# Reworked decode of the first head of prompt block 0 in the expert search: both index halves in one pass, gate softmax moved later

A Trainium2 kernel in raw Bass, reviewed for correctness before it was run.

## The reference

~~~python
import math, functools
import jax, jax.numpy as jnp
from jax import lax
import numpy as np
D_MODEL = 1024
BATCH = 1
SEQ = 512
DEPTH = 1
DEC_BATCH = 1
DEC_SEQ = 64
PAST_LEN = 1024
CHUNK = 64
Q_BLOCK = 128
FOX_HEADS = D_MODEL // 128
FOX_DH = 64
DIFF_HEADS = D_MODEL // 256
DIFF_DH = 64
FOX_W = FOX_HEADS * FOX_DH
DIFF_W = DIFF_HEADS * 2 * DIFF_DH
MIX_W = FOX_W + DIFF_W
IN_W = 3 * FOX_W + FOX_HEADS + 3 * DIFF_W
REL_BUCKETS = 32
REL_MAX_DIST = 128
PEER_HEADS = 8
PEER_KEYS = 128
PEER_EXPERTS = PEER_KEYS * PEER_KEYS
PEER_QDIM = 256
PEER_TOPK = 16
PEER_BLOCK = 128
LN_EPS = 1e-5
NEG_INF = -1e30
DEEP_ALPHA = (2 * DEPTH) ** 0.25
DEEP_BETA = (8 * DEPTH) ** -0.25
kernel_name = "hybrid_fox_diffattn_peer_stream_step"
def _layer_norm(x, g, b):
    xf = x.astype(jnp.float32)
    mu = jnp.mean(xf, -1, keepdims=True)
    var = jnp.mean(jnp.square(xf - mu), -1, keepdims=True)
    return ((xf - mu) * lax.rsqrt(var + LN_EPS) * g.astype(jnp.float32) + b.astype(jnp.float32)).astype(x.dtype)
def _rms_norm(x, g):
    xf = x.astype(jnp.float32)
    return (xf * lax.rsqrt(jnp.mean(jnp.square(xf), -1, keepdims=True) + LN_EPS) * g.astype(jnp.float32)).astype(x.dtype)
def _rel_bucket(rel):
    half = REL_BUCKETS // 2
    max_exact = half // 2
    ret = jnp.where(rel > 0, half, 0)
    n = jnp.abs(rel)
    nf = jnp.maximum(n, 1).astype(jnp.float32)
    large = max_exact + (jnp.log(nf / max_exact) / math.log(REL_MAX_DIST / max_exact) * (half - max_exact)).astype(jnp.int32)
    large = jnp.minimum(large, half - 1)
    return ret + jnp.where(n < max_exact, n, large)
def _sweep(block_fn, n_q):
    qblk = min(Q_BLOCK, n_q)
    nblk = n_q // qblk
    out = lax.map(lambda i: block_fn(i * qblk, qblk), jnp.arange(nblk))
    out = jnp.moveaxis(out, 0, 1)
    return out.reshape(out.shape[0], n_q, *out.shape[3:])
def _fox_attend(q, k, v, d_q, d_k, q_off):
    pos_k = jnp.arange(k.shape[1])
    d_qT = jnp.swapaxes(d_q, 1, 2)
    d_kT = jnp.swapaxes(d_k, 1, 2)
    scale = FOX_DH ** -0.5
    def block(s, qblk):
        qb = lax.dynamic_slice_in_dim(q, s, qblk, 1)
        dqb = lax.dynamic_slice_in_dim(d_qT, s, qblk, 2)
        pos_q = q_off + s + jnp.arange(qblk)
        logits = jnp.einsum('bqhd,bkhd->bhqk', qb, k, preferred_element_type=jnp.float32) * scale
        logits = logits + (dqb[..., :, None] - d_kT[..., None, :])
        mask = pos_k[None, :] <= pos_q[:, None]
        p = jax.nn.softmax(jnp.where(mask, logits, NEG_INF), axis=-1)
        return jnp.einsum('bhqk,bkhd->bqhd', p.astype(v.dtype), v)
    return _sweep(block, q.shape[1])
def _diff_attend(q1, q2, k1, k2, v, lam, rel_table, q_off):
    pos_k = jnp.arange(k1.shape[1])
    scale = DIFF_DH ** -0.5
    def block(s, qblk):
        pos_q = q_off + s + jnp.arange(qblk)
        bias = jnp.moveaxis(rel_table[_rel_bucket(pos_k[None, :] - pos_q[:, None])], -1, 0).astype(jnp.float32)
        mask = (pos_k[None, :] // CHUNK) <= (pos_q[:, None] // CHUNK)
        def probs(qx, kx):
            qb = lax.dynamic_slice_in_dim(qx, s, qblk, 1)
            lg = jnp.einsum('bqhd,bkhd->bhqk', qb, kx, preferred_element_type=jnp.float32) * scale + bias
            return jax.nn.softmax(jnp.where(mask, lg, NEG_INF), axis=-1)
        w = probs(q1, k1) - lam * probs(q2, k2)
        return jnp.einsum('bhqk,bkhe->bqhe', w.astype(v.dtype), v)
    return _sweep(block, q1.shape[1])
def _token_mixers(x, past, layer_idx, w_in, b_f, lam_q1, lam_k1, lam_q2, lam_k2, subln_g, w_out, rel_table):
    B, T, _ = x.shape
    h = x @ w_in
    cuts = [FOX_W, 2 * FOX_W, 3 * FOX_W, 3 * FOX_W + FOX_HEADS,
            3 * FOX_W + FOX_HEADS + DIFF_W, 3 * FOX_W + FOX_HEADS + 2 * DIFF_W]
    fq, fk, fv, fg, dq, dk, dv = jnp.split(h, cuts, axis=-1)
    fq = fq.reshape(B, T, FOX_HEADS, FOX_DH)
    fk = fk.reshape(B, T, FOX_HEADS, FOX_DH)
    fv = fv.reshape(B, T, FOX_HEADS, FOX_DH)
    logf = jax.nn.log_sigmoid(fg.astype(jnp.float32) + b_f.astype(jnp.float32))
    dq = dq.reshape(B, T, DIFF_HEADS, 2, DIFF_DH)
    dk = dk.reshape(B, T, DIFF_HEADS, 2 * DIFF_DH)
    dv = dv.reshape(B, T, DIFF_HEADS, 2 * DIFF_DH)
    if past is None:
        fk_all, fv_all, logf_all, dk_all, dv_all = fk, fv, logf, dk, dv
    else:
        c_fk, c_fv, c_lf, c_dk, c_dv = past
        fk_all = jnp.concatenate([c_fk, fk], axis=1)
        fv_all = jnp.concatenate([c_fv, fv], axis=1)
        logf_all = jnp.concatenate([c_lf.astype(jnp.float32), logf], axis=1)
        dk_all = jnp.concatenate([c_dk, dk], axis=1)
        dv_all = jnp.concatenate([c_dv, dv], axis=1)
    P = fk_all.shape[1] - T
    d_cum = jnp.cumsum(logf_all, axis=1)
    fox = _fox_attend(fq, fk_all, fv_all, d_cum[:, P:], d_cum, P)
    lam_init = 0.8 - 0.6 * math.exp(-0.3 * layer_idx)
    lam = (jnp.exp(jnp.sum(lam_q1.astype(jnp.float32) * lam_k1.astype(jnp.float32)))
           - jnp.exp(jnp.sum(lam_q2.astype(jnp.float32) * lam_k2.astype(jnp.float32))) + lam_init)
    dk_all = dk_all.reshape(dk_all.shape[0], dk_all.shape[1], DIFF_HEADS, 2, DIFF_DH)
    diff = _diff_attend(dq[..., 0, :], dq[..., 1, :], dk_all[..., 0, :], dk_all[..., 1, :], dv_all, lam, rel_table, P)
    diff = _rms_norm(diff, subln_g) * (1.0 - lam_init)
    mixed = jnp.concatenate([fox.reshape(B, T, FOX_W), diff.reshape(B, T, DIFF_W)], axis=-1)
    return mixed @ w_out, (fk, fv, logf, dk, dv)
def _peer(x, w_pq, sub_keys, u_tab, v_tab):
    B, T, D = x.shape
    n = B * T
    pad = (-n) % PEER_BLOCK
    xb = jnp.pad(x.reshape(n, D), ((0, pad), (0, 0))).reshape(-1, PEER_BLOCK, D)
    def block(xs):
        q = (xs @ w_pq).reshape(PEER_BLOCK, PEER_HEADS, 2, PEER_QDIM // 2)
        sc = jnp.einsum('thpd,hpnd->thpn', q, sub_keys, preferred_element_type=jnp.float32)
        s, i = lax.top_k(sc, PEER_TOPK)
        cand = (s[:, :, 0, :, None] + s[:, :, 1, None, :]).reshape(PEER_BLOCK, PEER_HEADS, PEER_TOPK * PEER_TOPK)
        cidx = (i[:, :, 0, :, None] * PEER_KEYS + i[:, :, 1, None, :]).reshape(PEER_BLOCK, PEER_HEADS, PEER_TOPK * PEER_TOPK)
        top, sel = lax.top_k(cand, PEER_TOPK)
        eidx = jnp.take_along_axis(cidx, sel, axis=-1)
        g = jax.nn.softmax(top, axis=-1)
        hid = jnp.einsum('td,thkd->thk', xs, u_tab[eidx])
        a = (g * jax.nn.gelu(hid.astype(jnp.float32), approximate=False)).astype(xs.dtype)
        return jnp.einsum('thk,thkd->td', a, v_tab[eidx])
    y = lax.map(block, xb).reshape(-1, D)[:n]
    return y.reshape(B, T, D)
def _trunk(x, past, w_in, b_f, lam_q1, lam_k1, lam_q2, lam_k2, subln_g, w_out, rel_bias,
           ln1_g, ln1_b, ln2_g, ln2_b, peer_wq, peer_subkeys, peer_u, peer_v):
    rows = []
    for l in range(DEPTH):
        past_l = None if past is None else tuple(c[l] for c in past)
        attn, new = _token_mixers(x, past_l, l, w_in[l], b_f[l], lam_q1[l], lam_k1[l], lam_q2[l], lam_k2[l],
                                  subln_g[l], w_out[l], rel_bias)
        x = _layer_norm(DEEP_ALPHA * x + attn, ln1_g[l], ln1_b[l])
        x = _layer_norm(DEEP_ALPHA * x + _peer(x, peer_wq[l], peer_subkeys[l], peer_u[l], peer_v[l]), ln2_g[l], ln2_b[l])
        rows.append(new)
    stacked = [jnp.stack(r, axis=0) for r in zip(*rows)]
    return x, stacked
def setup_inputs(seed: int = 0) -> dict:
    key = jax.random.key(seed)
    ks = jax.random.split(key, 32)
    f32 = jnp.float32
    nrm = lambda k, shape, s=1.0: jax.random.normal(k, shape, f32) * s
    col_scale = jnp.concatenate([
        jnp.ones((2 * FOX_W,), f32), jnp.full((FOX_W,), DEEP_BETA, f32),
        jnp.ones((FOX_HEADS + 2 * DIFF_W,), f32), jnp.full((DIFF_W,), DEEP_BETA, f32)])
    return {
        "x_prompt": nrm(ks[0], (BATCH, SEQ, D_MODEL)),
        "x_sample": nrm(ks[1], (DEC_BATCH, DEC_SEQ, D_MODEL)),
        "cache_fox_k": nrm(ks[2], (DEPTH, DEC_BATCH, PAST_LEN, FOX_HEADS, FOX_DH)),
        "cache_fox_v": nrm(ks[3], (DEPTH, DEC_BATCH, PAST_LEN, FOX_HEADS, FOX_DH), DEEP_BETA),
        "cache_fox_logf": jax.nn.log_sigmoid(jax.random.uniform(ks[4], (DEPTH, DEC_BATCH, PAST_LEN, FOX_HEADS), f32, 1.0, 5.0)),
        "cache_diff_k": nrm(ks[5], (DEPTH, DEC_BATCH, PAST_LEN, DIFF_HEADS, 2 * DIFF_DH)),
        "cache_diff_v": nrm(ks[6], (DEPTH, DEC_BATCH, PAST_LEN, DIFF_HEADS, 2 * DIFF_DH), DEEP_BETA),
        "w_in": nrm(ks[7], (DEPTH, D_MODEL, IN_W), D_MODEL ** -0.5) * col_scale,
        "b_f": jax.random.uniform(ks[8], (DEPTH, FOX_HEADS), f32, 1.0, 4.0),
        "lam_q1": nrm(ks[9], (DEPTH, DIFF_DH), 0.1),
        "lam_k1": nrm(ks[10], (DEPTH, DIFF_DH), 0.1),
        "lam_q2": nrm(ks[11], (DEPTH, DIFF_DH), 0.1),
        "lam_k2": nrm(ks[12], (DEPTH, DIFF_DH), 0.1),
        "subln_g": 1.0 + nrm(ks[13], (DEPTH, 2 * DIFF_DH), 0.02),
        "w_out": nrm(ks[14], (DEPTH, MIX_W, D_MODEL), MIX_W ** -0.5 * DEEP_BETA),
        "rel_bias": nrm(ks[15], (REL_BUCKETS, DIFF_HEADS), 0.5),
        "ln1_g": 1.0 + nrm(ks[16], (DEPTH, D_MODEL), 0.02),
        "ln1_b": nrm(ks[17], (DEPTH, D_MODEL), 0.02),
        "ln2_g": 1.0 + nrm(ks[18], (DEPTH, D_MODEL), 0.02),
        "ln2_b": nrm(ks[19], (DEPTH, D_MODEL), 0.02),
        "peer_wq": nrm(ks[20], (DEPTH, D_MODEL, PEER_HEADS * PEER_QDIM), D_MODEL ** -0.5),
        "peer_subkeys": nrm(ks[21], (DEPTH, PEER_HEADS, 2, PEER_KEYS, PEER_QDIM // 2), (PEER_QDIM // 2) ** -0.5),
        "peer_u": nrm(ks[22], (DEPTH, PEER_EXPERTS, D_MODEL), D_MODEL ** -0.5),
        "peer_v": nrm(ks[23], (DEPTH, PEER_EXPERTS, D_MODEL), DEEP_BETA),
    }
def reference(x_prompt, x_sample, cache_fox_k, cache_fox_v, cache_fox_logf, cache_diff_k, cache_diff_v,
              w_in, b_f, lam_q1, lam_k1, lam_q2, lam_k2, subln_g, w_out, rel_bias,
              ln1_g, ln1_b, ln2_g, ln2_b, peer_wq, peer_subkeys, peer_u, peer_v):
    y_prompt, (p_fk, p_fv, p_lf, p_dk, p_dv) = _trunk(
        x_prompt, None, w_in, b_f, lam_q1, lam_k1, lam_q2, lam_k2, subln_g, w_out, rel_bias,
        ln1_g, ln1_b, ln2_g, ln2_b, peer_wq, peer_subkeys, peer_u, peer_v)
    y_sample, (s_fk, s_fv, s_lf, s_dk, s_dv) = _trunk(
        x_sample, (cache_fox_k, cache_fox_v, cache_fox_logf, cache_diff_k, cache_diff_v),
        w_in, b_f, lam_q1, lam_k1, lam_q2, lam_k2, subln_g, w_out, rel_bias,
        ln1_g, ln1_b, ln2_g, ln2_b, peer_wq, peer_subkeys, peer_u, peer_v)
    return (y_prompt, y_sample, p_fk, p_fv, p_lf, p_dk, p_dv, s_fk, s_fv, s_lf, s_dk, s_dv)
_drawn_inputs = setup_inputs
def setup_inputs(seed=0):
    import zlib
    import numpy as np
    out = dict(_drawn_inputs(seed))
    spreads = {}
    factors = {'cache_fox_logf': 12.473,
     'lam_q1': 3.017,
     'lam_k1': 4.803,
     'subln_g': 2.709,
     'ln2_g': 8.337,
     'ln2_b': 8.215,
     'cache_fox_k': 2.668}
    for name, (base, spread) in spreads.items():
        noise = np.random.default_rng([zlib.crc32(name.encode()), seed]).standard_normal(out[name].shape)
        drawn = base * np.exp(spread * noise) if base else spread * noise
        out[name] = __import__('jax').numpy.asarray(drawn.astype(out[name].dtype))
    for name, factor in factors.items():
        out[name] = (out[name] * factor).astype(out[name].dtype)
    return out
~~~

## The kernel before

This version passed the check below.

Parts that the change does not touch are left out, as marked.

~~~python
from contextlib import ExitStack
import math
import numpy as np
import concourse.bass as bass
from concourse import mybir
ALU = mybir.AluOpType
ACT = mybir.ActivationFunctionType
AX = mybir.AxisListType
F32 = mybir.dt.float32
U32 = mybir.dt.uint32
P = 128
D = 1024
KT = D // P
SEQ, DEC, PAST = 512, 64, 1024
NBP = SEQ // P
NB = NBP + 1
FOX_HEADS, DH = 8, 64
GROUPS = 8
MATS = 2 * GROUPS
SKEYS = PAST + P
QSCALE = DH ** -0.5
MASKED = -1e30 / QSCALE
HEADS, NKEYS, TOPK = 8, 128, 16
HALVES = 2 * HEADS
CAND = TOPK * TOPK
SLOTS = HEADS * TOPK
NEG_MAX = -3.0e38
EPS = 1e-5
ALPHA = 2.0 ** 0.25
LAM_INIT = 0.8 - 0.6 * math.exp(-0.3 * 0)
BUCKETS, MAX_DIST = 32, 128
REACH = PAST + P
FLEN = REACH + SEQ
TPL = 2 * SEQ - P
PROMPT_PART = (REACH - (SEQ - P) - (P - 1), TPL + P - 1, P)
NEAR = PAST - MAX_DIST
SAMPLE_PART = (NEAR + P - (DEC - 1), MAX_DIST + DEC + DEC - 1, DEC)
SETUP_ROWS = 4
FCH = FLEN // SETUP_ROWS
SMP = NBP
LAST = NB - 1
WRING = 5
HELD = 4
O_STEPS = 14
M_STEPS, PAIR_STEPS = 6, 21
H_STEPS, O0_STEPS = 6, 9
SHARED = 2
XN = 2 * P + DEC
XCOLS = {2: slice(0, P), 3: slice(P, 2 * P), SMP: slice(2 * P, XN)}
Q_OUT = {0: 4, 1: 8, 3: 10, SMP: 12}
K_OUT, V_OUT = {0: 2, 1: 4, SMP: 5}, {0: 2, 1: 4, SMP: 5}
D_DONE = {0: 1, 1: 2, 2: 3, 3: 3, SMP: 4}
SH_V, SH_ALL = 2, 2 + HALVES // 2
LEFT = (6, 7)
LEFT_PART = (6, 8)
W_ORDER = {0: tuple(range(6)), 1: LEFT + tuple(range(6)), 2: tuple(range(HEADS)), SMP: tuple(range(HEADS))}
W_BASE = (0, 6, 14, 22, 30)
def w_base(p):
    return W_BASE[min(p, 3)]
def w_steps(p):
    return len(W_ORDER[p]) + 2
def x_steps(p):
    return {0: 13, 1: 13, SHARED: 54, 3: 2, SMP: 6}[p]
def parts_of(p):
    return ((0, 1), (1, 3), (3, 6), LEFT_PART) if p == 0 else ((0, search_heads(p)),) if p == SMP else ((0, 1), (1, 4), (4, 8))
def search_heads(p):
    return HEADS // 2 if p == SMP else HEADS
def t_plan(p):
    plan, ends = [], {h1 - 1: n for n, (_, h1) in enumerate(parts_of(p))}
    nh = search_heads(p)
    rounds = [(r if r < nh else None, r - 1 if r else None) for r in range(nh + 1)]
    if p < SMP:
        rounds = [(0, None), (None, 0), (1, None)] + rounds[2:]
    if p == 0:
        rounds = rounds[:8 - 1] + [(None, 5), (6, None), (7, 6), (None, 7)]
    for r in rounds:
        plan += [("round", r, s) for s in range(4)]
        if r[1] in ends:
            plan += [("decode", ends[r[1]], s) for s in range(5)]
    return plan
def t0_marks():
    out = []
    for steps, lo, hi in ((4, -27.3, -27.0), (4, -26.9, -26.5), (5, -25.2, -24.8), (4, -24.5, -22.0), (4, -21.0, 2.0),
                          (4, 4.0, 7.0), (5, 7.0, 10.0), (17, 10.0, 34.0), (17, 69.5, 86.0)):
        out += [lo + (k + 0.5) * (hi - lo) / steps for k in range(steps)]
    return out
SEARCH = {1: ((13, 88, 106), (21, 106, 136), (21, 136, 176)),
          2: ((13, 211, 222), (21, 222, 250), (21, 250, 309)),
          3: ((13, 348, 359), (21, 359, 384), (21, 384, 434))}
def pair_marks(lo):
    return [lo + m for m in (0.5, 2.0, 3.5, 5.0, 6.5)] + [lo + 8.0 + 1.3 * c for c in range(KT)]\
        + [lo + m for m in (18.8, 20.0, 21.2, 23.2, 24.4, 26.4, 27.6, 28.6)]
def even(steps, lo, hi):
    return [lo + (k + 0.5) * (hi - lo) / steps for k in range(steps)]
def shared_marks(lo, hi):
    out, parts = [], ((2, 2.2), (16, 21.8), (2 * MATS, 36.2), (4, 2.8))
    at, unit = lo, (hi - lo) / sum(width for _, width in parts)
    for steps, width in parts:
        out += even(steps, at, at + unit * width)
        at += unit * width
    return out
PART_BASE = [sum(len(parts_of(q)) for q in range(p)) for p in range(NB + 1)]
def part_at(p, at):
    if p == SMP:
        return PART_BASE[NB]
    return PART_BASE[p] + 1 + next(n for n, (_, h1) in enumerate(parts_of(p)) if at < h1 * TOPK)
PART_STARTS = {(p, h0 * TOPK if p < SMP else 0) for p in range(NB) for h0, _ in parts_of(p)}
URING, VRING = 6, 6
GUESTS, GUEST_FROM, GUEST_TO = 2, 28, 86
V_GUESTS = 1
U_MORE, V_MORE = ((GUEST_FROM, GUESTS), (288, 1), (330, 6), (376, 2)), ((GUEST_FROM, V_GUESTS), (282, 3), (330, 4), (372, 3))
D_MORE = ((372, 8),)
GRP = 4
MARKS = 16
BY_GROUP = 384
DRING = 8
JSLOTS = NBP * SLOTS + DEC
U_LENT = 6
U_LAG, H_LAG = 3, 2
D_LAG = U_LAG + H_LAG + GRP - 1
V_LAG = D_LAG + 3
V_AT = V_LAG - U_LAG
J_STEPS = JSLOTS + V_LAG
def part_of(k):
    return min(k // SLOTS, NBP)
def on_tensor(k):
    p = part_of(k)
    at = k - p * SLOTS
# ... lines 129 to 136 left out
    if 156 <= k < 176 or 232 <= k < 268:
        return k % 6 != 5
    lo, hi = ((62, 66), (0, 0), (110, 128), (3, 94))[p]
    return lo <= at < hi or k % 3 != 2
X_PSUM = 384
PE_COUNT = [0]
for _k in range(JSLOTS):
    PE_COUNT.append(PE_COUNT[-1] + on_tensor(_k))
def ring_plan(count, first, more, guests=0):
    order, had, last, plan, n = list(range(first)), {}, {}, [], first
    more = dict(more)
    for k in range(count):
# ... lines 149 to 153 left out
        b = order.pop(0)
        order.append(b)
        plan.append((b, last.get(b), had.get(b, 0)))
        last[b], had[b] = k, had.get(b, 0) + 1
    return plan
U_PLAN = ring_plan(JSLOTS, URING, U_MORE, GUESTS)
V_PLAN = ring_plan(JSLOTS - U_LENT, VRING, V_MORE, V_GUESTS)
D_PLAN = ring_plan(PE_COUNT[JSLOTS], DRING, [(PE_COUNT[k], n) for k, n in D_MORE])
U_LAST, V_LAST = ({b: k for k, (b, _, _) in enumerate(plan)} for plan in (U_PLAN, V_PLAN))
U_GONE = max(U_LAST[URING + n] for n in range(GUESTS))
V_GONE = V_LAST[VRING]
LENT = [e for e in sorted(U_LAST.items(), key=lambda e: e[1]) if e[1] > U_GONE][:U_LENT]
U_BUFS, V_BUFS = (first + sum(n for _, n in more) for first, more in ((URING, U_MORE), (VRING, V_MORE)))
# ... lines 167 to 178 left out
BAND = 32
BIAS_ROW = SEQ + P - 1
T_ROUNDS = [mats(p) * len(rounds_of(p)) for p in range(NB)]
STAGES = {1: ((5, 26), (26, 54), (54, 65), (65, 81), (88, 176)),
# ... lines 183 to 185 left out
MID = {1: range(26, 50), 2: range(156, 188), 3: range(232, 256)}
def mid_slots(p):
    return MID[p]
MID_OF = {k: p for p in range(1, SMP) for k in mid_slots(p)}
X_AGAIN = range(260, 272)
COPIES = (259.5, 373.5, 410.5)
T_BASE = [sum(T_ROUNDS[:p]) for p in range(NB + 1)]
def spans():
    out = [("j", 0, J_STEPS, 0.0, float(J_STEPS))]
    for p in range(NB):
        if p == 0:
            x, a, o, w, t = (-100.0, -72.0), (-79.2, -45.0), (-45.0, -30.0), (-30.0, -22.0), (-27.3, 86.0)
            out.append(("h", 0, H_STEPS, -58.5, -46.0))
        else:
            x, a, o, w, t = STAGES[p]
            if p < SMP:
                out.append(("c", p, 1, MID[p].start, MID[p].start + 1.0))
        out += [("x", p, x_steps(p)) + x, ("a", p, a_steps(p)) + a, ("t", p, len(t_plan(p))) + t]
        if p == 3:
            out.append(("m", p, M_STEPS) + o)
        else:
            out += [("o", p, PAIR_STEPS if p == SMP else O_STEPS if p else O0_STEPS) + o, ("w", p, w_steps(p)) + w]
        end = float(min((p + 1) * SLOTS, JSLOTS) + V_LAG)
        late = 4.0 if p == SMP - 1 else 0.0
        out.append(("f", p, 1, end + 1.0 + late, end + 2.0 + late))
        rows, to = ((222.6, 231.0), (367.4, 374.6), (399.0, 410.0), (end + 4.0 + late, end + 14.0 + late), (end + 4.0, end + 7.0))[p]
        out.append(("n", p, 3, rows, to))
    out.append(("c", 0, 3, 0.0, 0.0))
    return out
def weave(lanes):
    marks = []
    for name, p, steps, lo, hi in spans():
        at = even(steps, lo, hi)
        if (name, p) == ("t", 0):
            at = t0_marks()
        elif name == "t" and p in SEARCH:
            at = [m for piece in SEARCH[p] for m in even(*piece)]
        elif (name, p) == ("c", 0):
            at = COPIES
        elif (name, p) == ("x", SHARED):
            at = shared_marks(lo, hi)
        elif (name, p) == ("o", SMP):
            at = pair_marks(lo)
        assert len(at) == steps
        marks += [(m, name, p) for m in at]
    live = {}
# ... lines 232 to 238 left out
EARLY = 14
EARLY_AT = {("wo", 4): 6, ("wo", 5): 1, ("wo", 6): 1, ("wo", 7): 1, ("wq", 0): 1, ("wq", 1): 1, ("wq", 2): 1, ("wq", 3): 1, ("wq", 4): 1}
# ... lines 241 to 256 left out
STREAM = [(p,) + t for p in range(NB) for t in x_tiles(p) + y_tiles(p)]
WHERE = {t: n for n, t in enumerate(STREAM)}
def build(nc, a, o, scr):
    with ExitStack() as ctx:
        def sb(name, shape, dt=F32):
            return ctx.enter_context(nc.sbuf_tensor(name, shape, dt))
        def sem(name):
            return ctx.enter_context(nc.semaphore(name))
# ... lines 265 to 274 left out
        q_pad = sb("q_pad", [P, GROUPS, 2, P])
        sub_k = sb("sub_k", [P, HALVES, NKEYS])
        x1 = [sb(f"x1_{n}", [P, D]) for n in range(3)]
        y_acc = [sb(f"y_acc{n}", [P, D]) for n in range(2)]
# ... lines 279 to 299 left out
        d_neg = sb("d_neg", [P, SKEYS])
        sc = sb("sc", [P, HALVES, NKEYS])
        sc_flat = sc[:, :, :].rearrange("p h n -> p (h n)")
        xT_s = sc[:, 0:KT, :]
        sc_s = q_pad[:, 0:GROUPS // 2, :, :].rearrange("p g h q -> p (g h) q")
        sc_s_flat = sc_s.rearrange("p h n -> p (h n)")
        sc_left = vS[:, 3, 0:2 * len(LEFT) * NKEYS].rearrange("p (h n) -> p h n", n=NKEYS)
        sc_left_flat = vS[:, 3, 0:2 * len(LEFT) * NKEYS]
        lam_v = x1[0][:, 0:4 * DH].rearrange("p (c n) -> p c n", n=DH)
        NK = PAST + DEC
# ... lines 310 to 337 left out
        subln = sb("subln", [P, P])
        iota16 = sb("iota16", [P, TOPK])
        cand = sb("cand", [P, CAND])
        cand2 = sb("cand2", [P, CAND])
        work = sb("work", [P, 2, NKEYS])
        top_v = sb("top_v", [P, HALVES, TOPK])
        top_i = sb("top_i", [P, HALVES, TOPK], U32)
        best_v = sb("best_v", [P, HEADS, TOPK])
        best_i = sb("best_i", [P, HEADS, TOPK], U32)
        pick = sb("pick", [P, 2, SLOTS], U32)
        rowid = sb("rowid", [P, 2, SLOTS])
        g_next = sb("g_next", [P, SLOTS])
        idx = [sb(f"idx{n}", [P, SLOTS], U32) for n in range(2)]
        g = [sb(f"g{n}", [P, SLOTS]) for n in range(2)]
        neg_max = sb("neg_max", [P, MATS])
        row_sum = sb("row_sum", [P, MATS])
        row_inv = sb("row_inv", [P, MATS])
        sum8 = sb("sum8", [P, 2, HEADS])
        stats = sb("stats", [P, 2, 6])
        mv = sb("mv", [P, 2])
# ... lines 358 to 376 left out
        acc = ctx.enter_context(nc.psum_tensor("acc", [P, D], F32))
        mixer = ctx.enter_context(nc.psum_tensor("mixer", [P, 6 * 512], F32))
# ... lines 379 to 539 left out
        def x_sync(sp, p):
            if p < SMP:
                wait(sp, wo_done, KT * p)
                if p == 2:
                    sp.wait_ge(qh_done, 2 * (w_base(1) + len(LEFT)))
                sp.dma_start(xT[:, :, :].rearrange("p c q -> p (c q)"), a["xT"][p * P:(p + 1) * P, :]).then_inc(xT_in, 16)
            if p == 3:
# ... lines 547 to 549 left out
            for kind, i in x_tiles(p):
                load(sp, p, kind, i)
                if p == SHARED and (kind, i) == ("wv", 7):
                    sp.wait_ge(sc_done, w_base(SHARED))
                    for b, cols in XCOLS.items():
                        src = a["xT"][b * P:(b + 1) * P, :].rearrange("p (c q) -> p c q", q=P)
                        sp.dma_start(xs[:, :, cols], src[:, :, 0:cols.stop - cols.start]).then_inc(xs_in, 16)
                if p == 0 and (kind, i) == ("qk", 0):
                    sp.dma_start(wg[:, :, :].rearrange("p c n -> p (c n)"), a["w_g"]).then_inc(s_const, 16)
# ... lines 559 to 573 left out
        def stores(sp, p):
# ... lines 575 to 589 left out
            if p >= SHARED:
                cols = XCOLS[p]
                sp.dma_start(ldst[:, 0:cols.stop - cols.start], lf_wait[:, cols]).then_inc(out_lf[p % 2], 16)
            else:
                sp.dma_start(ldst, logf[:, p, :]).then_inc(out_lf[p % 2], 16)
# ... lines 595 to 1102 left out
        def shared_scalar(act):
            for t in range(x_steps(SHARED)):
# ... lines 1105 to 1113 left out
                if t in (11, 19):
# ... lines 1115 to 1118 left out
                    nc.scalar.copy(vS[:, 2:4, cols], mixer[:, at:at + 2 * 512].rearrange("p (b n) -> p b n", n=512))
                    nc.scalar.copy(v_wait[:, cols], mixer[0:DEC, at + 2 * 512:at + 3 * 512]).then_inc(shared_out, 1)
                n = (t - 23) // 4
                if t % 4 == 3 and 0 <= n < MATS // 2:
# ... lines 1123 to 1126 left out
                    if n < 4:
                        for half in range(2):
                            r = slice(half * DH, (half + 1) * DH)
                            nc.scalar.copy(q_pad[r, 2 * n:2 * n + 2, half, :], two[r, :, XCOLS[2]])
                        nc.scalar.copy(q_wait[:, 2 * n:2 * n + 2, :], two[:, :, P:XN]).then_inc(shared_out, 1)
                    else:
                        nc.scalar.copy(kT[:, 2 * n - 8:2 * n - 6, 2 * P:4 * P], two[:, :, 0:2 * P])
                        nc.scalar.copy(k_wait[:, 2 * n - 8:2 * n - 6, :], two[:, :, XCOLS[SMP]]).then_inc(shared_out, 1)
                yield
        def placed_scalar(act, p):
            frames = DEC if p == SMP else P
            for t in range(x_steps(p)):
                if t == 0:
                    act.wait_ge(shared_out, SH_ALL)
                    act.wait_ge(s_done, MATS * p)
                    for half in range(2):
                        r = slice(half * DH, (half + 1) * DH)
                        to = slice((1 - half) * DEC, (2 - half) * DEC) if p == SMP else slice(0, P)
                        own = slice(P, P + DEC) if p == SMP else slice(0, P)
                        nc.scalar.copy(q_pad[r, :, half, to], q_wait[r, :, own]).then_inc(q_out, 1)
                if p == SMP and t == 1:
                    keys_gone(act)
# ... lines 1149 to 1344 left out
        def w_scalar(act, p):
            n, order = w_base(p), W_ORDER[p]
            cols = P + DEC if p == SMP else P
            def query(at):
                if 0 <= at < len(order):
# ... lines 1350 to 1352 left out
                    wide = 4 * P if p == 1 and order[at] in LEFT else 2 * cols
                    nc.scalar.copy(qh[at % 2][:, 0:wide], ps_o[:, at % 2, 0:wide]).then_inc(qh_out, 1)
            def score(at):
                if 0 <= at < len(order) and (p, at) != (0, 0):
# ... lines 1357 to 1375 left out
        def t_scalar(act, p):
            for kind, n, s in t_plan(p):
                if (kind, s) == ("decode", 0):
                    act.wait_ge(top_done, PART_BASE[p] + n + 1)
                    h0, h1 = parts_of(p)[n]
                    nc.scalar.activation(g_next[:, h0 * TOPK:h1 * TOPK], best_v[:, h0:h1, :].rearrange("p h k -> p (h k)"),
# ... lines 1382 to 1472 left out
        def shared_vector(dve, chain):
            link = chain.link
            z, na, e, u, l, t5 = gx
            for t in range(x_steps(SHARED)):
# ... lines 1477 to 1486 left out
                if t == 16:
                    dve.wait_ge(gate_u, SHARED + 1)
                    dve.wait_ge(gate_l, SHARED + 1)
                    link(nc.vector.tensor_scalar(u, u, -1.0, None, ALU.add))
                    link(nc.vector.tensor_scalar(na, u, 0.0, None, ALU.is_equal))
                    link(nc.vector.tensor_scalar(u, u, 1e-30, None, ALU.max))
                    link(nc.vector.reciprocal(t5, u))
                if t == 18:
                    link(nc.vector.tensor_tensor(l, l, t5, ALU.mult))
                    link(nc.vector.tensor_tensor(l, l, na, ALU.add))
                    link(nc.vector.tensor_tensor(l, l, e, ALU.mult))
                    nc.vector.scalar_tensor_tensor(lf_wait, z, 0.0, l, ALU.min, ALU.subtract).then_inc(logf_done, 1)
                if t == 20:
                    dve.wait_ge(logf_done, SHARED + 1)
# ... lines 1501 to 1506 left out
        def sample_forget(dve, chain):
            link = chain.link
            dd = d_neg[32:32 + FOX_HEADS, :]
            for t in range(x_steps(SMP)):
# ... lines 1511 to 1517 left out
                if t == 4:
                    keys_gone(dve)
                    nc.vector.tensor_copy(pairs.rearrange("p g (h q) -> p (g h) q", q=DEC),
                                          ident[32:32 + FOX_HEADS, 32:32 + FOX_HEADS].unsqueeze(2).broadcast_to([FOX_HEADS, FOX_HEADS, DEC]))
                    nc.vector.tensor_scalar(dd[:, 0:PAST + DEC], dd[:, 0:PAST + DEC], -1.0 / QSCALE, None, ALU.mult).then_inc(d_done, 1)
                yield
        def x_vector(dve, p, chain):
            if p >= SHARED:
                if p == SHARED:
                    yield from shared_vector(dve, chain)
                elif p == SMP:
                    yield from sample_forget(dve, chain)
                else:
# ... lines 1531 to 1536 left out
            for t in range(x_steps(p)):
# ... lines 1538 to 1548 left out
                if t == 5:
                    dve.wait_ge(gate_u, p + 1)
                    dve.wait_ge(gate_l, p + 1)
                    link(nc.vector.tensor_scalar(u, u, -1.0, None, ALU.add))
                    link(nc.vector.tensor_scalar(na, u, 0.0, None, ALU.is_equal))
                    link(nc.vector.tensor_scalar(u, u, 1e-30, None, ALU.max))
                    link(nc.vector.reciprocal(t5, u))
                if t == 7:
                    link(nc.vector.tensor_tensor(l, l, t5, ALU.mult))
                    link(nc.vector.tensor_tensor(l, l, na, ALU.add))
                    link(nc.vector.tensor_tensor(l, l, e, ALU.mult))
                    nc.vector.scalar_tensor_tensor(lf_row, z, 0.0, l, ALU.min, ALU.subtract).then_inc(logf_done, 1)
                if t == 9:
                    dve.wait_ge(logf_done, p + 1)
# ... lines 1563 to 1653 left out
        def o0_vector(dve, chain):
            link, mixed = chain.link, x1[0]
            for t in range(O0_STEPS):
                if t == 0:
# ... lines 1658 to 1660 left out
                    link(nc.vector.tensor_tensor(y_sq, df, df, ALU.mult))
                    nc.vector.tensor_reduce(ms4[:, 0, :], y_sq.rearrange("p (h n) -> p h n", h=4), AX.X, ALU.add).then_inc(rms_v, 1)
                    dve.wait_ge(rms_r, 1)
                    link(nc.vector.reciprocal(ms4[:, 2, :], ms4[:, 1, :]))
                    d4 = mixed[:, 512:D].rearrange("p (h n) -> p h n", h=4)
                    link(nc.vector.tensor_tensor(d4, d4, ms4[:, 2, :].unsqueeze(2).broadcast_to([P, 4, P]), ALU.mult))
                    nc.vector.tensor_tensor(d4, d4, subln[:, :].unsqueeze(1).broadcast_to([P, 4, P]), ALU.mult).then_inc(mix_done, 1)
                if t == 3:
                    for hf in range(2):
# ... lines 1670 to 1673 left out
                if t == 5:
                    dve.wait_ge(ln_v, 1)
                    for hf in range(2):
# ... lines 1677 to 1679 left out
                        last = nc.vector.scalar_tensor_tensor(mixed[:, c], acc_p[hf], mv[:, 0:1], gain0[:, c],
                                                              ALU.subtract, ALU.mult)
                        if hf == 0:
                            dve.wait_ge(ln_r, 1)
# ... lines 1684 to 1690 left out
        def mix_norm(dve, p, chain, t):
# ... lines 1692 to 1694 left out
            if t == 0:
# ... lines 1696 to 1702 left out
                link(nc.vector.tensor_tensor(y_sq[r, :], df, df, ALU.mult))
                nc.vector.tensor_reduce(ms4[r, 0, :], y_sq[r, :].rearrange("p (h n) -> p h n", h=4), AX.X, ALU.add).then_inc(rms_v, 1)
            else:
                dve.wait_ge(rms_r, p + 1)
                link(nc.vector.reciprocal(ms4[r, 2, :], ms4[r, 1, :]))
                d4 = mixed[r, 512:D].rearrange("p (h n) -> p h n", h=4)
                link(nc.vector.tensor_tensor(d4, d4, ms4[r, 2, :].unsqueeze(2).broadcast_to([frames, 4, P]), ALU.mult))
                nc.vector.tensor_tensor(d4, d4, subln[r, :].unsqueeze(1).broadcast_to([frames, 4, P]), ALU.mult).then_inc(mix_done, 1)
        def m_vector(dve, p, chain):
            for t in range(M_STEPS):
# ... lines 1713 to 1715 left out
        def o_vector(dve, p, chain):
            link, mixed = chain.link, x1[p % 3]
            for t in range(O_STEPS):
# ... lines 1719 to 1726 left out
                if t == 9:
                    dve.wait_ge(ln_r, p + 1)
                    link(nc.vector.reciprocal(rstd[:, 1:2], rstd[:, 0:1]))
                    nc.vector.tensor_scalar(mixed[:, :], ps_o2, mv[:, 0:1], rstd[:, 1:2], ALU.subtract, ALU.mult).then_inc(attn_read, 1)
                    dve.wait_ge(attn_read, p)
                    dve.wait_ge(ln1_row, 2 * p + 1)
# ... lines 1733 to 1737 left out
        def pair_vector(dve, chain):
            link, m3, ms = chain.link, x1[3 % 3], x1[SMP % 3]
            for t in range(PAIR_STEPS):
# ... lines 1741 to 1750 left out
                if t == 15:
# ... lines 1752 to 1754 left out
                    link(nc.vector.reciprocal(rstd_s[:, 1:2], rstd_s[:, 0:1]))
                    nc.vector.tensor_scalar(m3[:, :], ps_o2, mv[:, 0:1], rstd[:, 1:2], ALU.subtract, ALU.mult).then_inc(attn_read, 1)
                    for hf in range(2):
                        last = nc.vector.tensor_scalar(ms[:, hf * 512:(hf + 1) * 512], acc_s[hf], mv_s[:, 0:1], rstd_s[:, 1:2],
                                                       ALU.subtract, ALU.mult)
                    link(last)
                    dve.wait_ge(attn_read, 3)
# ... lines 1762 to 1769 left out
        def t_vector(dve, p, chain):
            link = chain.link
            own, own_flat = (sc_s, sc_s_flat) if p == SMP else (sc, sc_flat)
            tv = top_v[:, :, :].rearrange("p (h a) k -> p h a k", a=2)
            ti = top_i[:, :, :].rearrange("p (h a) k -> p h a k", a=2)
            c3 = cand[:, :].rearrange("p (i j) -> p i j", j=TOPK)
            g3 = g_next[:, :].rearrange("p (h k) -> p h k", k=TOPK)
            flat = best_i[:, :, :].rearrange("p h k -> p (h k)")
            def last_eight(h):
                return nc.vector.max_index(best_i[:, h, 8:16], best_v[:, h, 8:16], cand2[:, :])
            def search(heads, s):
                r, h = heads
                halves = (2 * r, 2 * r + 1) if r is not None else ()
                src = {n: own[:, n, :] for n in halves}
                if p == 0 and r in LEFT:
                    src = {n: sc_left[:, n - 2 * LEFT[0], :] for n in halves}
                if p == 0 and r == 0:
                    src = {n: ps_s[:, n * P:(n + 1) * P] for n in halves}
                if s == 0:
                    for n in halves:
                        if p == 0 and r == 0:
                            dve.wait_ge(sc_done, 1)
                        elif p == 0 and r in LEFT:
                            dve.wait_ge(sc_out, w_base(1) + W_ORDER[1].index(r) + 1)
                        else:
                            dve.wait_ge(sc_out, w_base(p) + W_ORDER[SMP if p == 3 else p].index(r) + 1 + HEADS - search_heads(p))
                        last = nc.vector.max(top_v[:, n, 0:8], src[n])
                    if h is not None:
                        if h and all(h1 != h for _, h1 in parts_of(p)):
                            last_eight(h - 1)
                        last = nc.vector.tensor_tensor(c3, tv[:, h, 0, :].unsqueeze(2).broadcast_to([P, TOPK, TOPK]),
                                                       tv[:, h, 1, :].unsqueeze(1).broadcast_to([P, TOPK, TOPK]), ALU.add)
                elif s == 1:
                    for n in halves:
                        nc.vector.max_index(top_i[:, n, 0:8], top_v[:, n, 0:8], src[n])
                        last = nc.vector.match_replace(work[:, n % 2, :], top_v[:, n, 0:8], src[n], NEG_MAX)
                    if h is not None:
                        last = nc.vector.max(best_v[:, h, 0:8], cand[:, :])
                elif s == 2:
                    for n in halves:
                        last = nc.vector.max(top_v[:, n, 8:16], work[:, n % 2, :])
                    if h is not None:
                        nc.vector.max_index(best_i[:, h, 0:8], best_v[:, h, 0:8], cand[:, :])
                        last = nc.vector.match_replace(cand2[:, :], best_v[:, h, 0:8], cand[:, :], NEG_MAX)
                else:
                    for n in halves:
                        last = nc.vector.max_index(top_i[:, n, 8:16], top_v[:, n, 8:16], work[:, n % 2, :])
                        if (p, r, n) == (0, 0, 0):
                            last.then_inc(sc_out, 1)
                    if h is not None:
                        last = nc.vector.max(best_v[:, h, 8:16], cand2[:, :])
                link(last)
            def decode(n, s):
                h0, h1 = parts_of(p)[n]
                nh = h1 - h0
                cols = slice(h0 * TOPK, h1 * TOPK)
                oh = sc_left_flat if p == 0 and h0 in LEFT else own_flat[:, h0 * CAND:h1 * CAND]
                oh3 = oh.rearrange("p (s j) -> p s j", j=TOPK)
                oh4 = oh.rearrange("p (h s j) -> p h s j", s=TOPK, j=TOPK)
                r, to = slice(0, P), cols
                def same(half):
                    link(nc.vector.tensor_tensor(oh3, pick[:, half, cols].unsqueeze(2).broadcast_to([P, nh * TOPK, TOPK]),
                                                 iota16[:, :].unsqueeze(1).broadcast_to([P, nh * TOPK, TOPK]), ALU.is_equal))
                def number(half):
                    link(nc.vector.tensor_tensor(oh4, oh4, ti[:, h0:h1, half, :].unsqueeze(2).broadcast_to([P, nh, TOPK, TOPK]),
                                                 ALU.mult))
                if s == 0:
                    last_eight(h1 - 1)
                    link(nc.vector.tensor_copy(sum8[:, 0, h0:h1], best_v[:, h0:h1, 0]))
                    nc.vector.tensor_scalar(pick[:, 0, cols], flat[:, cols], 4, None, ALU.logical_shift_right)
                    link(nc.vector.tensor_scalar(pick[:, 1, cols], flat[:, cols], TOPK - 1, None, ALU.bitwise_and))
                    nc.vector.tensor_tensor(best_v[:, h0:h1, :], best_v[:, h0:h1, :],
                                            sum8[:, 0, h0:h1].unsqueeze(2).broadcast_to([P, nh, TOPK]), ALU.subtract)\
                        .then_inc(top_done, 1)
                elif s == 1:
                    same(0)
                    number(0)
                elif s == 2:
                    link(nc.vector.tensor_reduce(rowid[:, 0, cols], oh3, AX.X, ALU.add))
                    same(1)
                elif s == 3:
                    number(1)
                    link(nc.vector.tensor_reduce(rowid[:, 1, cols], oh3, AX.X, ALU.add))
                    nc.vector.scalar_tensor_tensor(idx[p % 2][r, to], rowid[r, 0, cols], float(NKEYS), rowid[r, 1, cols],
                                                   ALU.mult, ALU.add).then_inc(idx_done, 1)
                else:
                    dve.wait_ge(gexp_done, PART_BASE[p] + n + 1)
                    link(nc.vector.tensor_reduce(sum8[:, 0, h0:h1], g3[:, h0:h1, :], AX.X, ALU.add))
                    link(nc.vector.reciprocal(sum8[:, 1, h0:h1], sum8[:, 0, h0:h1]))
                    nc.vector.tensor_tensor(g[p % 2][r, to].rearrange("p (h k) -> p h k", k=TOPK), g3[r, h0:h1, :],
                                            sum8[r, 1, h0:h1].unsqueeze(2).broadcast_to([r.stop - r.start, nh, TOPK]),
                                            ALU.mult).then_inc(pick_done, 1)
                    dve.wait_ge(pick_done, PART_BASE[p] + n + 1)
            for kind, n, s in t_plan(p):
                if kind == "round":
                    search(n, s)
                else:
                    decode(n, s)
                yield
        def j_vector(dve, _):
            for j in range(J_STEPS):
                k = j - U_LAG
                if 0 <= k < JSLOTS:
                    p = part_of(k)
                    if k == p * SLOTS:
                        dve.wait_ge(x1_done, p + 1)
                    if k % GRP == 0 and k >= MARKS:
                        dve.wait_ge(gelu_done, (k - MARKS) // GRP + 1)
                    b, _, nth = U_PLAN[k]
                    dve.wait_ge(u_in[b], 16 * (nth + 1))
                    u, x = u_buf[b], x1[p % 3][:, :]
                    if k in MID_OF:
# ... lines 1882 to 1895 left out
                if v >= 0 and not on_tensor(v):
# ... lines 1897 to 1900 left out
                    if first and p == SMP:
                        dve.wait_ge(out_y[(SMP - 1) % 2], 32)
                    elif first:
                        dve.wait_ge(acc_made, p + 1)
                    else:
# ... lines 1906 to 1910 left out
                    if first and p == SMP:
                        nc.vector.tensor_scalar(y[:, :], v_buf[b], by, None, ALU.mult).then_inc(vD_used, 1)
                    elif v == JSLOTS - 1:
                        for hf in range(2):
                            c = slice(hf * 512, (hf + 1) * 512)
# ... lines 1916 to 1937 left out
        def n_vector(dve, p, chain):
# ... lines 1939 to 1947 left out
            for hf in range(2):
                c = slice(hf * 512, (hf + 1) * 512)
                was, by = (acc_s[hf], gain_s[:, c]) if p == SMP else (y[:, c], gain[:, c])
                link(nc.vector.scalar_tensor_tensor(y[:, c], was, mv2[:, n, 0:1], by, ALU.subtract, ALU.mult))
            dve.wait_ge(ln2_r, p + 1)
            link(nc.vector.reciprocal(rstd2[:, n, 1:2], rstd2[:, n, 0:1]))
# ... lines 1954 to 1961 left out
        def gather(pool, table, k):
# ... lines 1963 to 1965 left out
            if table == "peer_u":
                if (p, at) in PART_STARTS:
                    pool.wait_ge(idx_done, part_at(p, at))
                buf, landed_, own = u_buf[b], u_in[b], b < URING
                if before is not None:
# ... lines 1971 to 1977 left out
            if table == "peer_v" and b >= V_BUFS:
                pool.wait_ge(u_used, LENT[b - V_BUFS][1] + 1)
            elif before is None and not own:
                first, more = (URING, U_MORE) if table == "peer_u" else (VRING, V_MORE)
                if b < first + more[0][1]:
                    pool.wait_ge(qk_done, MATS + EARLY)
                elif b < first + more[0][1] + more[1][1]:
                    pool.wait_ge(q_out, Q_OUT[SMP])
                    pool.wait_ge(k_out, K_OUT[SMP])
                    pool.wait_ge(v_out, V_OUT[SMP])
                    pool.wait_ge(d_done, D_DONE[SMP])
                elif b < first + more[0][1] + more[1][1] + more[2][1]:
                    pool.wait_ge(o_done, a_end(SMP))
                else:
                    pool.wait_ge(qh_done, 2 * W_BASE[SMP])
            pool.indirect_dma_start(buf, None, a[table],
                                    bass.IndirectOffsetOnAxis(ap=idx[p % 2][:, at:at + 1], axis=0)).then_inc(landed_, 16)
        block = ctx.enter_context(nc.Block())
        @block.sync
# ... lines 1997 to 2014 left out
        def _(pool):
# ... lines 2016 to 2019 left out
            nc.gpsimd.memset(smask_tile[:, PAST:PAST + DEC], 0.0)
            nc.gpsimd.iota(iota16[:, :], [[1, TOPK]], 0, 0, allow_small_or_imprecise_dtypes=True)
            nc.gpsimd.memset(smask_tile[:, PAST + DEC:SKEYS], MASKED).then_inc(s_made, 1)
            pool.wait_ge(s_made, 1)
# ... lines 2024 to 2086 left out
        def _(dve):
# ... lines 2088 to 2099 left out
            far = ident[0:BUCKETS, BUCKETS // 2 - 1:BUCKETS // 2]
            nc.vector.tensor_scalar(onehot_r, onehot_r, far, None, ALU.subtract).then_inc(s_far, 1)
            dve.wait_ge(s_lame, 1)
            chain.link(nc.vector.tensor_tensor(lam_s[:, 4:5], lam_s[:, 3:4], lam_s[:, 2:3], ALU.subtract))
            chain.link(nc.vector.tensor_scalar(lam_s[:, 5:6], lam_s[:, 4:5], LAM_INIT, None, ALU.subtract))
            dve.wait_ge(s_zero, 1)
            def o_lane(p):
# ... lines 2107 to 2112 left out
def _bucket(rel):
    half, exact = BUCKETS // 2, BUCKETS // 4
    n = abs(rel)
    steps = sum(n ** (half - exact) >= exact ** (half - exact) * (MAX_DIST // exact) ** k for k in range(1, half - exact))
    return (half if rel > 0 else 0) + (n if n < exact else exact + steps)
def kernel(**inputs):
    import concourse.bacc as bacc
# ... lines 2120 to 2132 left out
    arrays = {
# ... lines 2134 to 2139 left out
        "w_pq": tiled(x["peer_wq"][0]),
        "sub_k": x["peer_subkeys"][0].reshape(HALVES, NKEYS, P).transpose(2, 0, 1).reshape(P, HALVES * NKEYS),
        "ln": np.stack([x[k][0] for k in ("ln1_g", "ln1_b", "ln2_g", "ln2_b")]),
        "lam": np.broadcast_to(np.concatenate([x[k][0] for k in ("lam_q1", "lam_k1", "lam_q2", "lam_k2")]), (P, 4 * DH)),
        "subln": np.broadcast_to(x["subln_g"][0], (P, P)),
        "rel": x["rel_bias"],
        "onehot": np.array([[r == _bucket(i - REACH) for i in range(FLEN)] for r in range(BUCKETS)], np.float32),
# ... lines 2147 to 2156 left out
    ins = {k: nc.dram_tensor(f"in_{k}", v.shape, mybir.dt.from_np(v.dtype), kind="ExternalInput").ap()
           for k, v in arrays.items()}
    o = {k: nc.dram_tensor(f"out_{k}", s, F32, kind="ExternalOutput").ap() for k, s in outs.items()}
    scr = {k: nc.dram_tensor(f"scr_{k}", s, F32, kind="Internal").ap()
# ... lines 2161 to 2168 left out
    for rows, t in ((slice(0, SEQ), SEQ), (slice(SEQ, SEQ + DEC), DEC)):
        out.append([k[rows, :512].reshape(1, 1, t, 8, DH), v[rows, :512].reshape(1, 1, t, 8, DH),
                    lf[rows].reshape(1, 1, t, 8), k[rows, 512:].reshape(1, 1, t, 4, P), v[rows, 512:].reshape(1, 1, t, 4, P)])
    return (y[None, :SEQ], y[None, SEQ:SEQ + DEC], *out[0], *out[1])
~~~

## The change

The change shortens the path from block 0's first head search to its expert indices, so the gathers of the first sixteen slots can start sooner. Both halves of the picked index are compared, multiplied and reduced together in a 512-column scratch taken from the `sc` rows of heads 6 and 7, whose block 0 scores live in `sc_left`. The max subtraction that feeds the gate softmax runs only after `idx_done` is raised. The normalisation step moves behind head 1's search round, so the Vector engine need not wait for the exponentials straight away.

~~~diff
--- before.py
+++ after.py
@@ -75,13 +75,15 @@
         rounds = rounds[:8 - 1] + [(None, 5), (6, None), (7, 6), (None, 7)]
     for r in rounds:
         plan += [("round", r, s) for s in range(4)]
         if r[1] in ends:
-            plan += [("decode", ends[r[1]], s) for s in range(5)]
+            plan += [("decode", ends[r[1]], s) for s in range(4 if (p, r[1]) == (0, 0) else 5)]
+        if (p, r) == (0, (1, None)):
+            plan.append(("decode", 0, 4))
     return plan
 def t0_marks():
     out = []
-    for steps, lo, hi in ((4, -27.3, -27.0), (4, -26.9, -26.5), (5, -25.2, -24.8), (4, -24.5, -22.0), (4, -21.0, 2.0),
+    for steps, lo, hi in ((4, -27.3, -27.0), (4, -26.9, -26.5), (4, -25.2, -24.8), (4, -24.5, -22.0), (1, -21.9, -21.5), (4, -21.0, 2.0),
                           (4, 4.0, 7.0), (5, 7.0, 10.0), (17, 10.0, 34.0), (17, 69.5, 86.0)):
         out += [lo + (k + 0.5) * (hi - lo) / steps for k in range(steps)]
     return out
 SEARCH = {1: ((13, 88, 106), (21, 106, 136), (21, 136, 176)),
@@ -1832,9 +1834,31 @@
                                                  iota16[:, :].unsqueeze(1).broadcast_to([P, nh * TOPK, TOPK]), ALU.is_equal))
                 def number(half):
                     link(nc.vector.tensor_tensor(oh4, oh4, ti[:, h0:h1, half, :].unsqueeze(2).broadcast_to([P, nh, TOPK, TOPK]),
                                                  ALU.mult))
-                if s == 0:
+                def spread():
+                    link(nc.vector.tensor_copy(sum8[:, 0, h0:h1], best_v[:, h0:h1, 0]))
+                    nc.vector.tensor_tensor(best_v[:, h0:h1, :], best_v[:, h0:h1, :],
+                                            sum8[:, 0, h0:h1].unsqueeze(2).broadcast_to([P, nh, TOPK]), ALU.subtract)\
+                        .then_inc(top_done, 1)
+                if (p, n) == (0, 0) and s < 4:
+                    two = sc_flat[:, 2 * LEFT[0] * NKEYS:HALVES * NKEYS].rearrange("p (a s j) -> p a s j", s=TOPK, j=TOPK)
+                    wide = [P, 2, TOPK, TOPK]
+                    if s == 0:
+                        last_eight(0)
+                        nc.vector.tensor_scalar(pick[:, 0, cols], flat[:, cols], 4, None, ALU.logical_shift_right)
+                        link(nc.vector.tensor_scalar(pick[:, 1, cols], flat[:, cols], TOPK - 1, None, ALU.bitwise_and))
+                    elif s == 1:
+                        link(nc.vector.tensor_tensor(two, pick[:, :, cols].unsqueeze(3).broadcast_to(wide),
+                                                     iota16[:, :].unsqueeze(1).unsqueeze(1).broadcast_to(wide), ALU.is_equal))
+                    elif s == 2:
+                        link(nc.vector.tensor_tensor(two, two, ti[:, 0, :, :].unsqueeze(2).broadcast_to(wide), ALU.mult))
+                        link(nc.vector.tensor_reduce(rowid[:, :, cols], two, AX.X, ALU.add))
+                    else:
+                        nc.vector.scalar_tensor_tensor(idx[0][r, to], rowid[r, 0, cols], float(NKEYS), rowid[r, 1, cols],
+                                                       ALU.mult, ALU.add).then_inc(idx_done, 1)
+                        spread()
+                elif s == 0:
                     last_eight(h1 - 1)
                     link(nc.vector.tensor_copy(sum8[:, 0, h0:h1], best_v[:, h0:h1, 0]))
                     nc.vector.tensor_scalar(pick[:, 0, cols], flat[:, cols], 4, None, ALU.logical_shift_right)
                     link(nc.vector.tensor_scalar(pick[:, 1, cols], flat[:, cols], TOPK - 1, None, ALU.bitwise_and))
~~~

## The check

The check is the build for the chip, then a run in the instruction-level simulator with its race detector on. The run must end, and the outputs must be finite and agree with the reference within bounds. The ways it can end:

A. it passes
B. a data race: two accesses to the same memory (SBUF, PSUM or DRAM) that nothing orders, a PSUM bank conflict among them
C. a semaphore race: a wait that different increments can meet, or an increment or clear that is not ordered with a wait and can change what the wait sees
D. deadlock or hang: instructions wait on each other for ever, whether the build finds the cycle, the simulator stops, or the run times out
E. NaN or inf turns up in an output or on the way
F. wrong values: finite, but they differ from the reference by more than the check allows
G. a read of memory that was never written or still holds another tile's data, or an access out of bounds
H. the build refuses the kernel: no space, an operand or instruction that the hardware rules do not allow, or a check of the builder such as low-precision accumulation
I. the chip stops the program with an error

## The review, before the run

**Plan and marks.** `t_plan(0)` has 11 rounds of 4 steps, which is 44. The decodes add 4+1+5+5+5 = 20, making 64. `t0_marks` gives 4+4+4+4+1+4+4+5+17+17 = 64, so `assert len(at) == steps` holds. The single mark at -21.7 lies after round `(1, None)`, whose last mark is about -22.3, and before -18.1. Safe.

**Deadlock.** ACT waits for `top_done` at ("decode", 0, 0), mark -25.15. The Vector engine now raises it at s == 3, mark -24.85. Between those marks only the decode steps run on the Vector engine, and none of them waits for ACT. Round 1 needs `sc_out` ≥ 2 from ACT, but `top_done` has been raised by then. Step 4 waits for `gexp_done` ≥ 1, which follows `top_done`. No cycle.

**Semaphore counts.** Part 0 still raises `top_done`, `idx_done` and `pick_done` once each, in part order. The thresholds `PART_BASE[p] + n + 1` are unchanged.

**Scratch `two`.** Columns 12·128 to 16·128 are 512, equal to 2·16·16. Block 0 scores of heads 6 and 7 go to `sc_left`, and `xT_s` covers only the first 8 rows of `sc`. Block 1's scores reach these rows around mark 65, from ACT. ACT has by then waited for `top_done` ≥ 1, which is raised after the linked reduce. `two` is written before it is read. Other aliases of `sc` may sit in omitted lines, but none is visible for these rows.

**Shapes and values.** `pick[:, :, cols]` is [P,2,16] and broadcasts over j. `ti[:, 0, :, :]` is [P,2,16] and broadcasts over s. The reduce gives [P,2,16] for `rowid[:, :, cols]`. The arithmetic is the old one, with three free dimensions as in `oh4`.

**`best_v` and `sum8`.** `spread()` links the copy into `sum8` before subtracting. `last_eight` reads `best_v` at s == 0, and the link on `pick[:, 1]` separates that read from the overwrite. Step 4 rewrites `sum8` after several links. Safe.

**`rowid` to `idx`.** The reduce is linked at s == 2 before the s == 3 read. Safe.

**`best_i` to `pick`.** This is the doubtful place. `last_eight(0)` issues `max_index(best_i[:, h, 8:16], ...)` and its result is not linked.

In the old s == 0 the next instruction was `link(nc.vector.tensor_copy(sum8[:, 0, h0:h1], ...))`. Waiting for that copy on the in-order engine also proved the earlier `max_index` finished. Only then did `tensor_scalar(pick[:, 0, cols], flat[:, cols], 4, ...)` read `flat`.

The change moves the copy into `spread()` at s == 3, and the link goes with it. In the new s == 0 the shift follows `last_eight(0)` directly.

For n = 0, `cols` is 0:16 and `flat[:, 0:16]` is `best_i[:, 0, 0:16]`. Words 8 to 15 are exactly what the unfinished `max_index` is writing. The `pick[:, 1]` instruction reads the same words, and its link comes after it, too late to help. The previous link, at the end of round `(None, 0)`, was issued before `last_eight(0)`.

The Trainium skill's "VectorE: DVE Perf Modes" states that consecutive Vector instructions do not make a read-after-write safe without a semaphore. The kernel acts on that: every visible dependent Vector pair has a link or semaphore wait between them, down to the `u`, `na`, `t5` sequence. Elsewhere `last_eight(h - 1)` in `search` is unlinked only because the next instruction touches `cand` and the round ends with `link(last)`.

A race detector should report this pair on `best_i`. Least trust: the new s == 0 branch.

Chances: A 0.11, B 0.80, C 0.01, D 0.02, E 0.01, F 0.02, G 0.01, H 0.02, I 0.00.

Forecast: B

## The result

The version failed with a data race.

~~~text
RaceCondition: Single-core race (core 0)
READ(best_i) without proper synchronization with prior op WRITE(best_i) which is DVE instruction #113, but this READ is only synchronized with DVE instructions through #112.
Prior Instruction I-12579 : DVE MaxIndex wait:S[dve_link]>=32 out=[dt.uint32@best_i_set+8:[[128, 128], [1, 8]]] in=[dt.float32@best_v_set+8:[[128, 128], [1, 8]], dt.float32@cand2_set:[[256, 128], [1, 256]]] 
Current Instruction I-12580 : DVE TensorScalarPtr out=[dt.uint32@pick_set:[[256, 128], [1, 16]]] in=[dt.uint32@best_i_set:[[128, 128], [1, 16]], 4] op0=AluOpType.logical_shift_right reverse0=False op1=AluOpType.bypass reverse1=False apply_transpose=False is_tensor_scalar_addr=False is_scalar_tensor_tensor=False is_tensor_tensor_scan=False negate_second_output=False 
~~~

## The repair

A later version passed the same check. Against the failing version:

~~~diff
--- before.py
+++ after.py
@@ -1838,19 +1838,19 @@
                 def spread():
                     link(nc.vector.tensor_copy(sum8[:, 0, h0:h1], best_v[:, h0:h1, 0]))
                     nc.vector.tensor_tensor(best_v[:, h0:h1, :], best_v[:, h0:h1, :],
                                             sum8[:, 0, h0:h1].unsqueeze(2).broadcast_to([P, nh, TOPK]), ALU.subtract)\
                         .then_inc(top_done, 1)
                 if (p, n) == (0, 0) and s < 4:
                     two = sc_flat[:, 2 * LEFT[0] * NKEYS:HALVES * NKEYS].rearrange("p (a s j) -> p a s j", s=TOPK, j=TOPK)
                     wide = [P, 2, TOPK, TOPK]
                     if s == 0:
-                        last_eight(0)
+                        link(last_eight(0))
                         nc.vector.tensor_scalar(pick[:, 0, cols], flat[:, cols], 4, None, ALU.logical_shift_right)
                         link(nc.vector.tensor_scalar(pick[:, 1, cols], flat[:, cols], TOPK - 1, None, ALU.bitwise_and))
                     elif s == 1:
                         link(nc.vector.tensor_tensor(two, pick[:, :, cols].unsqueeze(3).broadcast_to(wide),
                                                      iota16[:, :].unsqueeze(1).unsqueeze(1).broadcast_to(wide), ALU.is_equal))
                     elif s == 2:
                         link(nc.vector.tensor_tensor(two, two, ti[:, 0, :, :].unsqueeze(2).broadcast_to(wide), ALU.mult))
                         link(nc.vector.tensor_reduce(rowid[:, :, cols], two, AX.X, ALU.add))
                     else:
~~~

## Why

The fault is a same-engine read after write on `best_i`. Step 0 of the new branch for `(p, n) == (0, 0)` opens with these lines:

`last_eight(0)`
`nc.vector.tensor_scalar(pick[:, 0, cols], flat[:, cols], 4, None, ALU.logical_shift_right)`

`last_eight` issues `max_index(best_i[:, h, 8:16], ...)` and returns it. With h = 0 it writes words 0·16 + 8 to 0·16 + 15 of each partition's row. `flat` is the same `best_i`, flattened. For part 0, `parts_of(0)` gives `(0, 1)`, head 0 alone, so `cols` is 0:16, and the shift reads words 0 to 15. The two accesses share words 8 to 15.

The tool's operands say the same. The write is `best_i_set+8:[[128, 128], [1, 8]]` and the read is `best_i_set:[[128, 128], [1, 16]]`. The instructions are I-12579 and I-12580, one after the other.

The printed `MaxIndex` carries `wait:S[dve_link]>=32`, and the `TensorScalarPtr` carries no wait. The wait before `MaxIndex` covers what came earlier, so at the read the known-finished prefix ends at Vector instruction #112. `MaxIndex` is #113. That is the message's "only synchronized with DVE instructions through #112".

The old step 0 also left `last_eight(h1 - 1)` unlinked, and it passed. Its next line was `link(nc.vector.tensor_copy(sum8[:, 0, h0:h1], best_v[:, h0:h1, 0]))`. Waiting for that later instruction of the same engine also covered the `max_index` before it. The read of `flat` came only after that wait.

The link stands on the copy into `sum8`, but its wait ordered `best_i` as well. The change moves copy and link together into `spread()`, called at s == 3, and nothing replaces the wait at s == 0.

The second reader, `link(nc.vector.tensor_scalar(pick[:, 1, cols], flat[:, cols], TOPK - 1, ...))`, was exposed in the same way. Its own link follows it and cannot help. The report names only the first pair.

The repair changes one line, `last_eight(0)` to `link(last_eight(0))`. The wait now stands between the `max_index` and both reads of `flat`, so this is a cure: it orders the real dependence and does not hide it. No other line changed, and the later version passed the same check. The combined compare, multiply and reduce in `two`, the moved normalisation step, the new marks and the late `top_done` therefore stay as written.

The body of `chain.link` is left out above. That it raises `dve_link` and makes the engine wait follows from its use and from the printed wait. The evidence does not say which code line is instruction #112. The last `link(last)` of round `(None, 0)` is the likely one. It also does not show what the extra wait costs in time.

## On a chip

Harm is possible on a chip: the skill page "VectorE: DVE Perf Modes" reports, as measured on trn2, that a Vector instruction reading the tail of what the previous one just wrote, with no semaphore between them, can see stale data. Here that tail is words 8 to 15 of `best_i`, so by the code's arithmetic the last eight of the sixteen chosen experts of head 0 could be wrong, with no error raised. This instruction pair itself was not run on a chip.

## The review in hindsight

The forecast was right, and it named the pair that the tool reported. The deciding step was to ask what the removed line had been ordering besides its own result: "Waiting for that copy on the in-order engine also proved the earlier `max_index` finished."

The review then turned the slices into word numbers: 0:16 for the read and 8 to 15 for the write. It also checked that neither the earlier link nor the later one stands between the two. "The previous link, at the end of round `(None, 0)`, was issued before `last_eight(0)`" agrees with the printed wait on `MaxIndex` and the prefix ending at #112.

The other points it judged safe (the scratch rows, the mark count, the `top_done` order and the move of `spread()`) agree with the repaired version, which left them all unchanged and passed.

## What to carry to other kernels

When a change moves or removes a waited-on instruction, list everything issued before it on that engine: its wait may also have ordered writes that have nothing to do with its own operands. For each helper that issues a write and leaves the wait to its caller, check every call site for a wait between that write and the first overlapping read. Turn the slices into element ranges, because a flattened view such as `flat` can hide that reader and writer share a tensor. Program order on the Vector engine is not enough for a read after write.
